# A change to a kernel

A Trainium2 kernel in Tile for eight cores. Each change is traced through the code before it is run; then its result is given, and at the end why.

## The inputs

From the reference program:

~~~python
D_MODEL = 1024
BATCH = 1
SEQ = 256
DEPTH = 2
HEAD_DIM = 64
D_MIX = D_MODEL
DN_HEADS = 6
DN_WIDTH = DN_HEADS * HEAD_DIM
FX_HEADS = 6
FX_WIDTH = FX_HEADS * HEAD_DIM
POOL_GROUPS = 4
POOL_WIDTH = D_MIX - DN_WIDTH - FX_WIDTH
POOL_GROUP_DIM = POOL_WIDTH // POOL_GROUPS
POOL_WINDOWS = (2, 4, 8, 16)
CONV_WIDTH = 4
DN_CHUNK = 64
FX_BLOCK = 128
D_FF = 2816
N_EXPERTS = 8
TOP_K = 2
D_FF_EXPERT = 1536
N_DENSE = (DEPTH + 1) // 2
N_MOE = DEPTH // 2
EPS = 1e-6
N_IN = 4 * DN_WIDTH + 2 * DN_HEADS + 3 * FX_WIDTH + FX_HEADS + POOL_WIDTH
kernel_name = 'hybrid_deltanet_fox_pool_moe'
F32 = jnp.float32
_drawn_inputs = setup_float32
def setup_float32(seed: int = 0) -> dict:
    key = jax.random.key(0)
    ks = list(jax.random.split(key, 32))
    counter = [0]
    def nk():
        counter[0] += 1
        return ks[counter[0] - 1]
    def nrm(shape, scale):
        return scale * jax.random.normal(nk(), shape, F32)
    def gain(shape):
        return 1.0 + nrm(shape, 0.05)
    L = DEPTH
    x = nrm((BATCH, SEQ, D_MODEL), 1.0)
    norm1 = gain((L, D_MODEL))
    w_in = nrm((L, D_MODEL, N_IN), D_MODEL ** -0.5)
    dn_conv = nrm((L, CONV_WIDTH, 3 * DN_WIDTH), CONV_WIDTH ** -0.5)
    dn_a_log = jnp.log(jax.random.uniform(nk(), (L, DN_HEADS), F32, 1.0, 16.0))
    dt0 = jnp.exp(jax.random.uniform(nk(), (L, DN_HEADS), F32, math.log(1e-3), math.log(1e-1)))
    dn_dt_bias = dt0 + jnp.log(-jnp.expm1(-dt0))
    dn_onorm = gain((L, HEAD_DIM))
    fx_qnorm = gain((L, HEAD_DIM))
    fx_knorm = gain((L, HEAD_DIM))
    fx_f_bias = 2.0 + nrm((L, FX_HEADS), 0.5)
    pool_w = nrm((L, POOL_GROUPS, POOL_GROUP_DIM, POOL_GROUP_DIM), POOL_GROUP_DIM ** -0.5)
    pool_scale = 1.0 + nrm((L, POOL_WIDTH), 0.1)
    w_out = nrm((L, D_MIX, D_MODEL), 0.5 * D_MIX ** -0.5)
    norm2 = gain((L, D_MODEL))
    ffn_gate = nrm((N_DENSE, D_MODEL, D_FF), D_MODEL ** -0.5)
    ffn_up = nrm((N_DENSE, D_MODEL, D_FF), D_MODEL ** -0.5)
    ffn_down = nrm((N_DENSE, D_FF, D_MODEL), 0.5 * D_FF ** -0.5)
    router = nrm((N_MOE, D_MODEL, N_EXPERTS), D_MODEL ** -0.5)
    moe_gate = nrm((N_MOE, N_EXPERTS, D_MODEL, D_FF_EXPERT), D_MODEL ** -0.5)
    moe_up = nrm((N_MOE, N_EXPERTS, D_MODEL, D_FF_EXPERT), D_MODEL ** -0.5)
    moe_down = nrm((N_MOE, N_EXPERTS, D_FF_EXPERT, D_MODEL), 0.5 * D_FF_EXPERT ** -0.5)
    return {'x': x, 'norm1': norm1, 'w_in': w_in, 'dn_conv': dn_conv, 'dn_a_log': dn_a_log,
            'dn_dt_bias': dn_dt_bias, 'dn_onorm': dn_onorm, 'fx_qnorm': fx_qnorm, 'fx_knorm': fx_knorm,
            'fx_f_bias': fx_f_bias, 'pool_w': pool_w, 'pool_scale': pool_scale, 'w_out': w_out,
            'norm2': norm2, 'ffn_gate': ffn_gate, 'ffn_up': ffn_up, 'ffn_down': ffn_down,
            'router': router, 'moe_gate': moe_gate, 'moe_up': moe_up, 'moe_down': moe_down}
def setup_float32(seed=0):
    import zlib
    import numpy as np
    out = dict(_drawn_inputs(seed))
    spreads = {}
    factors = {'fx_qnorm': 3.781, 'fx_knorm': 3.669}
    for name, (base, spread) in spreads.items():
        noise = np.random.default_rng([zlib.crc32(name.encode()), seed]).standard_normal(out[name].shape)
        drawn = base * np.exp(spread * noise) if base else spread * noise
        out[name] = __import__('jax').numpy.asarray(drawn.astype(out[name].dtype))
    for name, factor in factors.items():
        out[name] = (out[name] * factor).astype(out[name].dtype)
    return out
def setup_inputs():
    return {k: jnp.asarray(v).astype(jnp.bfloat16) for k, v in setup_float32(0).items()}
~~~

## The kernel

This version passes the check below. Parts that the changes do not touch are left out, as marked.

~~~python
import contextlib
import concourse.bass as bass
from concourse import mybir
F32 = mybir.dt.float32
BF = mybir.dt.bfloat16
I32 = mybir.dt.int32
AF = mybir.ActivationFunctionType
OP = mybir.AluOpType
AX = mybir.AxisListType
ET = mybir.EngineType
GROUPS = [list(range(8))]
AX8 = ("core_a", "core_b", "hbm")
EPS = 1e-6
NEG = -1.0e30
CLAMP = 40.0
LNEXP = "natural_log_exp_and_others"
def input_shard_spec():
    return {
        "w_out": (None, None, AX8),
        "ffn_gate": (None, None, AX8),
        "ffn_up": (None, None, AX8),
        "ffn_down": (None, AX8, None),
        "router": (None, AX8, None),
        "moe_gate": (None, AX8, None, None),
        "moe_up": (None, AX8, None, None),
        "moe_down": (None, AX8, None, None),
    }
def kernel(tc, ins, outs):
    nc = tc.nc
    with (
        tc.sbuf_pool(name="const", bufs=1) as cp,
        tc.sbuf_pool(name="work", bufs=1) as wp,
        tc.psum_pool(name="psum", bufs=2) as pp,
        nc.allow_low_precision("bf16 operands with fp32 accumulation"),
    ):
        with tc.manual_schedule(engines={ET.PE, ET.Activation, ET.DVE, ET.Pool}):
            _body(tc, nc, ins, outs[0], cp, wp, pp)
def _body(tc, nc, ins, out, cp, wp, pp):
    V, A, G, PE, SP = nc.vector, nc.scalar, nc.gpsimd, nc.tensor, nc.sync
    mm = PE.matmul
    def ct(shape, dt, name):
        return cp.tile(shape, dt, name=name)
    def wt(shape, dt, name, bufs=1):
        return wp.tile(shape, dt, name=name, tag=name, bufs=bufs)
    def ps(tag, shape, dt=F32):
        return pp.tile(shape, dt, name="ps_" + tag, tag=tag, bufs=1 if tag in ("c0", "c1") else 2)
    def rng(v, lo, hi):
        return nc.s_assert_within(v, lo, hi, skip_runtime_bounds_check_because="function of the core index in range(8)")
    def off(eng):
        pid = eng.partition_id()
        is6 = rng(eng.snap((pid * 43) >> 8), 0, 1)
        is7 = rng(eng.snap((pid + 1) >> 3), 0, 1)
        h = rng(eng.snap(pid - is6 - is7), 0, 5)
        return pid, is6, is7, h
    def spin(n, rhs=None, tag="pj"):
        w = 512 if rhs is None else 256
        p = ps(tag, [128, 512])
        for i in range(n):
            mm(p[:, 0:w], lhsT=warm[:, 0:128], rhs=warm[:] if rhs is None else rhs,
               start=True, stop=True)
    D = slice(0, 64)
    H = slice(64, 128)
    warm = ct([128, 512], BF, "warm")
    V.memset(warm[:], 0.0)
    pidv, is6v, is7v, hv = off(V)
    stg0 = ct([8, 128], BF, "stg0")
    A.dma_start(out=stg0[:], in_=ins["norm1"][0].rearrange("(k p) -> k p", p=128))
    A.preload_act_table_set(LNEXP)
    xtok = cp.tile([128, 2, 1024], BF, name="xtok", tag="ag", bufs=3)
# ... lines 70 to 73 left out
    for l in range(2):
        W3.append(cp.tile([128, 8, 3, 128], BF, name=f"W3_{l}", tag=f"W3_{l}"))
# ... lines 76 to 78 left out
    def load_wab(l, e):
        e.dma_start(out=wab[:, l, :, 0:12], in_=wv[l][:, :, 1536:1548])
        e.dma_start(out=wab[:, l, :, 12:18], in_=wv[l][:, :, 2700:2706])
    load_wab(0, A)
    stga = ct([24, 384], BF, "stga")
    A.dma_start(out=stga[:], in_=ins["dn_conv"].rearrange("l t (b c) -> (l t b) c", b=3))
    pb3 = ct([70, 3, 12], BF, "pb3")
    def load_pb3():
      for j, nm in enumerate(("dn_dt_bias", "dn_a_log", "fx_f_bias")):
        SP.dma_start(out=pb3[64:70, j, :], in_=ins[nm].rearrange("l h -> (l h)").unsqueeze(0).to_broadcast([6, 12]))
    pid, is6, is7, h = off(SP)
    def load_w3(l, b):
        if b == 0:
            o1 = h * 64 + is6 * (2706 - 320) + is7 * 128
            o2 = h * 64 + 1548 + is6 * (2770 - 1868) + is7 * 128
        else:
            o1 = h * 64 + 384 * b
            o2 = h * 64 + 1548 + 384 * b
        SP.dma_start(out=W3[l][:, :, b, 0:64], in_=wv[l][:, :, bass.ds(rng(SP.snap(o1), 0, 2898), 64)])
        SP.dma_start(out=W3[l][:, :, b, 64:128], in_=wv[l][:, :, bass.ds(rng(SP.snap(o2), 0, 2898), 64)])
    def load_w4(l):
        SP.dma_start(out=W4[l][:, :, 0:64], in_=wv[l][:, :, bass.ds(h * 64 + 1152, 64)])
# ... lines 101 to 119 left out
    def load_wo(l):
        wo = ins["w_out"][l]
        SP.dma_start(out=Wo[l][0:64, 0:6, 0:128], in_=wo[0:384, :].rearrange("(k p) c -> p k c", p=64))
        SP.dma_start(out=Wo[l][64:128, 0:6, 0:128], in_=wo[384:768, :].rearrange("(k p) c -> p k c", p=64))
        SP.dma_start(out=Wo[l][:, 6:8, 0:128], in_=wo[768:1024, :].rearrange("(k p) c -> p k c", p=128))
# ... lines 125 to 145 left out
    def load_moe(k):
        SP.dma_start(out=Mg[:, k:k + 2, :], in_=mg[:, k:k + 2, :])
        SP.dma_start(out=Mu[:, k:k + 2, :], in_=mu[:, k:k + 2, :])
    def load_moe_mid():
        V.memset(Mg[0:1, 2:6:2, 0:1], 0.0)
        V.memset(Mu[0:1, 2:6:2, 0:1], 0.0)
        load_moe(2)
        load_moe(4)
    def load_moe_rest():
        V.memset(Mg[0:1, 0:8:6, 0:1], 0.0)
        V.memset(Mu[0:1, 0:8:6, 0:1], 0.0)
        V.memset(Md[0:1, 0:8:4, 0:1], 0.0)
        for k in (0, 6):
            load_moe(k)
        for k in (0, 4):
            SP.dma_start(out=Md[:, k:k + 4, :], in_=md[:, k:k + 4, :])
    def load_moe_last():
        V.memset(Md[0:1, 8, 0:1], 0.0)
        SP.dma_start(out=Md[:, 8:12, :], in_=md[:, 8:12, :])
    spin(5)
    io_i = ct([128, 128], F32, "io_i")
    G.iota(io_i[:], pattern=[[1, 128]], base=0, channel_multiplier=0, allow_small_or_imprecise_dtypes=True)
    io_p = ct([128, 1], I32, "io_p")
    G.iota(io_p[:], pattern=[[0, 1]], base=0, channel_multiplier=1)
    epst = ct([128, 1], F32, "epst")
    G.memset(epst[:], EPS)
    R = slice(64, 70)
    clampt = ct([128, 1], F32, "clampt")
    G.memset(clampt[:], CLAMP)
    e6 = ct([70, 6], F32, "e6")
    G.memset(e6[R, :], 1.0)
    G.affine_select(out=e6[R, :], in_=e6[R, :], pattern=[[-1, 6]], compare_op=OP.is_equal,
                    fill=0.0, base=0, channel_multiplier=1)
    keep = ct([70, 256], BF, "keep")
    G.memset(keep[R, :], 1.0)
    TLF = ct([128, 128], F32, "TLF")
# ... lines 182 to 201 left out
    G.memset(tab[64:128, 4, 7:8], 16.0)
    bd = ct([128, 128], BF, "bd")
    G.memset(bd[:], 0.0)
    G.memset(bd[0:64, 0:64], 1.0)
    G.memset(bd[64:128, 64:128], 1.0 / 64)
    pwb = ct([128, 2, 128], BF, "pwb")
    U = ct([128, 2, 128], BF, "U")
# ... lines 209 to 215 left out
    V.tensor_copy(io_pf[:], io_p[:])
    ident = ct([128, 128], BF, "ident")
    V.tensor_scalar(ident[:], io_i[:], io_pf[:], None, OP.is_equal)
    identf = ct([128, 128], F32, "identf")
    V.tensor_scalar(identf[:], io_i[:], io_pf[:], None, OP.is_equal)
    jb = ct([128, 8], I32, "jb")
    jf = ct([128, 8], F32, "jf")
    for i, sh in enumerate((1, 4)):
        V.tensor_scalar(jb[:, i:i + 1], io_p[:], sh, None, OP.arith_shift_right)
    V.tensor_copy(jf[:, 0:2], jb[:, 0:2])
    def rsqrt(o, i, scale=1.0, post=-0.5):
        A.activation(o, i, AF.Ln, bias=epst[0:o.shape[0], :], scale=scale)
        A.activation(o, o, AF.Exp, scale=post)
    xT0 = cp.tile([128, 8, 256], BF, name="xT0", tag="ag", bufs=3)
    lmask = ct([128, 3, 128], BF, "lmask")
    for i, b in enumerate((2, 16)):
        vi = wt([128, 128], F32, "vi", 2)
        G.iota(vi[:], pattern=[[1, 128 // b], [0, b]], base=0, channel_multiplier=0,
               allow_small_or_imprecise_dtypes=True)
        G.tensor_scalar(lmask[:, 2 - 2 * i, :], vi[:], jf[:, i:i + 1], None, OP.is_equal)
    gT = ct([128, 8], F32, "gT")
    pg0 = ps("pj", [128, 8], BF)
    PE.transpose(pg0[:], stg0[:], ident[0:8, 0:8])
    V.tensor_copy(gT[:], pg0[:])
    junk = cp.tile([128, 8, 128], BF, name="junk", tag="agh", bufs=4)
    ss0 = ct([128, 2], F32, "ss0")
    for b in range(2):
        A.activation(junk[:].rearrange("p a b -> p (a b)"), xtok[:, b, :], AF.Square, accum_out=ss0[:, b:b + 1])
    rsqrt(ss0[:], ss0[:], 1.0 / 1024)
    stgA = ct([24, 64], BF, "stgA")
    for q, tag in enumerate(("c0", "c1", "fx", "pj")):
        if q == 2:
            V.tensor_copy(stgA[:], stga[:, bass.ds(hv * 64, 64)])
        px = ps(tag, [128, 2, 256], BF)
        for b in range(2):
# ... lines 251 to 253 left out
        for k in range(2):
# ... lines 255 to 257 left out
            else:
                A.activation(xT0[:, kk, :], px[:, k, :], AF.Copy, scale=gT[:, kk:kk + 1])
    def w4_cols(l):
        for j, (c0, s0) in enumerate(((hv, 0), (hv + 6, 1), (hv + 12, 2))):
            V.tensor_copy(W4[l][:, :, 64 + s0:70:3], wab[:, l, :, bass.ds(c0, 1)].to_broadcast([128, 8, 2]))
    cdiag = ct([64, 24, 128], BF, "cdiag")
# ... lines 264 to 266 left out
    def conv_cols():
        p = ps("sx", [64, 24], BF)
        PE.transpose(p[:], stgA[:], ident[0:24, 0:24])
        return p
    def conv_diags(l):
        for b in (1, 0, 2):
            conv_diag(l, b)
    def conv_diag(l, b):
        r = b * 8 + l * 4
        t = l * 12 + b
        c0 = 64 if b == 2 else 0
        G.tensor_tensor(cdiag[:, r:r + 4, c0:c0 + 64], ident[0:64, 0:64].unsqueeze(1).to_broadcast([64, 4, 64]),
                        sA_[:, t:t + 10:3].unsqueeze(2).to_broadcast([64, 4, 64]), OP.mult)
    pcc = conv_cols()
    spin(2)
    dg = wt([128, 2, 128], F32, "dg")
    for b in range(2):
# ... lines 284 to 287 left out
    def ecol(i):
        return e6[R, i:i + 1]
    rc_ = ct([70, 18], F32, "rc_")
    def rcol(i):
        return rc_[R, i:i + 1]
    V.tensor_tensor(rcol(0), ecol(0), ecol(3), OP.add)
    V.tensor_tensor(rcol(1), ecol(1), ecol(4), OP.add)
    V.tensor_scalar(rcol(2), rcol(0), 2.0, -1.0, OP.mult, OP.add)
    V.tensor_scalar(rcol(3), rcol(1), -1.0, 1.0, OP.mult, OP.add)
    V.scalar_tensor_tensor(rcol(10), ecol(2), -1.0, ecol(5), OP.mult, OP.subtract)
    V.tensor_scalar(rcol(8), ecol(0), -1.0, None, OP.mult)
    V.tensor_copy(rcol(9), ecol(3))
    V.tensor_tensor(rcol(15), ecol(3), ecol(4), OP.add)
    V.tensor_scalar(bcol[R, :], ecol(4), -1.0, None, OP.mult)
    fb = ct([70, 1], F32, "fb")
    V.tensor_tensor(fb[R, :], ecol(5), ecol(4), OP.subtract)
    mP = ct([128, 128], BF, "mP")
    mF = ct([128, 128], BF, "mF")
    sel = ct([128, 5], F32, "sel")
    hsel = sel[:, 0:1]
    psel = ct([128, 1], F32, "psel")
    nhsel = ct([128, 1], F32, "nhsel")
    def scan_consts():
        V.tensor_scalar(mP[:], io_i[:], io_pf[:], NEG, OP.is_lt, OP.mult)
        V.tensor_scalar(keep[R, :], keep[R, :], rcol(3), None, OP.mult)
    def sel_consts():
        V.tensor_copy(sel[:], tab[:, :, bass.ds(pidv, 1)].rearrange("p a o -> p (a o)"))
    def attn_consts():
        V.tensor_scalar(psel[:], hsel, -1.0, 1.0, OP.mult, OP.add)
        V.tensor_scalar(nhsel[:], hsel, -0.5, None, OP.mult)
        V.tensor_scalar(mF[:], io_i[:], io_pf[:], NEG, OP.is_gt, OP.mult)
    def more_consts():
        V.tensor_scalar(TLF[R, :], TLF[R, :], ecol(5), None, OP.mult)
    pr0 = ps("fx", [128, 256])
    for b in range(2):
        mm(pr0[:, 128 * b:128 * b + 128], lhsT=onesr[:], rhs=dg[:, b, :], start=True, stop=True)
    r0 = wt([128, 256], F32, "r")
    A.copy(r0[:], pr0[:])
    def first_r():
        return r0
    win = sel[:, 4:5]
    ic16 = ct([128, 16], F32, "ic16")
    pt6 = ct([70, 6], F32, "pt6")
    ea = ct([70, 2], F32, "ea")
    def head_params():
        V.tensor_copy(pt6[R, :], pb3[R, :, :].rearrange("p j (l h) -> p (j l) h", l=2)[:, :, bass.ds(hv, 1)].rearrange("p a o -> p (a o)"))
        V.tensor_scalar(rc_[R, 4:6], pt6[R, 0:2], rcol(0), None, OP.mult)
        V.scalar_tensor_tensor(rc_[R, 4:6], pt6[R, 4:6], rcol(10), rc_[R, 4:6], OP.mult, OP.add)
        A.activation(ea[R, :], pt6[R, 2:4], AF.Exp)
    def counts():
        V.tensor_scalar(ic16[:], io_i[:, 0:16], 1.0, win, OP.add, OP.min)
        V.reciprocal(ic16[:], ic16[:])
    def rscales(l):
        G.tensor_scalar(rcol(11 + l), ea[R, l:l + 1], ecol(0), -1.0, OP.mult, OP.mult)
        G.tensor_scalar(rcol(6 + l), ea[R, l:l + 1], ecol(3), -1.0, OP.mult, OP.mult)
        G.tensor_tensor(rcol(6 + l), rcol(6 + l), fb[R, :], OP.add)
        G.tensor_tensor(rcol(16 + l), rcol(6 + l), rcol(15), OP.mult)
    def masks():
        G.tensor_tensor(lmask[:, 1, :], lmask[:, 0, :], lmask[:, 2, :], OP.subtract)
        same16 = wt([128, 128], BF, "same16")
        upper = wt([128, 128], BF, "upper")
        G.tensor_copy(same16[:], lmask[:, 0, :])
        G.tensor_tensor(lmask[:, 0, :], ident[:], lmask[:, 2, :], OP.subtract)
        G.tensor_scalar(upper[:], io_i[:], io_pf[:], None, OP.is_gt)
        G.tensor_tensor(lmask[:, 0, :], lmask[:, 0, :], upper[:], OP.mult)
        G.tensor_scalar(lmask[:, 2, :], same16[:], -1.0, 1.0, OP.mult, OP.add)
    sT = ct([128, 12], F32, "sT")
    pls_ = ct([128, 2], F32, "pls_")
    scol = ct([128, 2], F32, "scol")
    onq = ct([64, 2], F32, "onq")
    res0 = ct([128, 256], F32, "res0")
    def late_params():
        p = ps("sx", [128, 12], BF)
        PE.transpose(p[:], stag[0:12, :], ident[0:12, 0:12])
        A.copy(sT[:], p[:])
        G.tensor_scalar(sT[:, 0:2], sT[:, 0:2], 0.125, None, OP.mult)
        G.tensor_scalar(onq[:], sT[0:64, 4:6], hsel[0:64, :], None, OP.mult)
        G.tensor_scalar(pls_[:], sT[:, 6:8], psel[:], None, OP.mult)
        G.tensor_scalar(scol[:], pls_[:], hsel, None, OP.add)
        for part, c0 in ((D, 0), (H, 64)):
            G.tensor_tensor(pwb[part, :, c0:c0 + 64], pw0[part], psel[part, :].unsqueeze(2).to_broadcast([64, 2, 64]),
                            OP.mult)
    def residual():
        pidp = PE.partition_id()
        pr = ps("c0", [128, 256])
        for b in range(2):
            mm(pr[:, b * 128:(b + 1) * 128], lhsT=xtok[:, b, bass.ds(pidp * 128, 128)], rhs=ident[:],
               start=True, stop=True)
        A.copy(res0[:], pr[:])
# ... lines 377 to 379 left out
    RI = ct([128, 144], F32, "RI")
# ... lines 381 to 384 left out
    def moe_consts():
        G.tensor_scalar(io1[:], io_i[:], 1.0, None, OP.add)
        G.tensor_scalar(tri[:], io_i[:], io_pf[:], None, OP.is_ge)
        G.memset(onesb[:], 1.0)
        G.memset(RI[:, 136:144], 0.0)
        G.tensor_copy(RI[:, 0:128], identf[:])
        G.tensor_tensor(Wr, Wrb[:], sT[:, 11:12].to_broadcast([128, 8]), OP.mult)
        G.tensor_copy(Wr2[:, 0:8], Wr)
        G.tensor_tensor(Wr2[:, 8:16], Wr, Wr2[:, 0:8], OP.subtract)
    def transpose_wo():
        for q in range(2):
            p = ps("pj", [128, 4, 128], BF)
            for k in range(4):
                PE.transpose(p[:, k, :], Wo[1][:, 4 * q + k, 0:128], ident[:])
            (A.copy if q else V.tensor_copy)(WoT[:, 4 * q:4 * q + 4, :], p[:])
    def router_image():
        p = ps("sx", [128, 8, 16])
        for k in range(8):
            mm(p[:, k, :], lhsT=WoT[:, k, :], rhs=Wr2[:], start=True, stop=True)
        V.tensor_reduce(Mr[:], p[:].rearrange("p k (a e) -> p k e a", a=2), AX.X, OP.add)
        V.tensor_copy(Wo[1][:, :, 128:136], Mr[:])
        V.tensor_tensor(Wo[1][:, :, 136:144], Mr[:], Wo[1][:, :, 128:136], OP.subtract)
    def exchange(sends, name):
        with multi([d for d, *_ in sends]) as send:
            for d, src, kind, pat in sends:
                send(d, src, kind, pat)
# ... lines 411 to 414 left out
            def send(d, src, kind, pat):
                sem = sems.pop(0)
                inc = cc.remote_dma_broadcast_einops(d[:], src, remote_sem=sem, **{kind: pat})
                pend.append((sem, inc, d))
            def wait():
                for sem, inc, d in pend:
                    cc.wait_inc(sem, inc, acquire=[d[:]])
                pend.clear()
# ... lines 423 to 425 left out
    def agtile(name):
        return cp.tile([128, 8, 256], BF, name=name, tag="ag", bufs=3)
    def allgather(src, name):
        dst = agtile(name)
        exchange([(dst, src, "repeat", "R p f -> S p R f")], name)
        return dst
    th = [slice(0, 128), slice(128, 256)]
    def times_g(res, gcol):
        rg = wt([128, 256], F32, "rg")
        V.tensor_scalar(rg[:], res[:], gcol, None, OP.mult)
        return rg
    def share_x(parts_, res, rg, gcol, rname, name, side=None):
# ... lines 438 to 441 left out
        for b in range(2):
            q = parts_(b)
            V.scalar_tensor_tensor(xs[:, th[b]], q[:], gcol, rg[:, th[b]], OP.mult, OP.add)
            V.tensor_tensor(nres[:, th[b]], q[:], res[:, th[b]], OP.add)
            A.activation(sq[:, th[b]], nres[:, th[b]], AF.Square)
        mm(p[:], lhsT=ones16[:], rhs=sq[:], start=True, stop=True)
        ssr = wt([16, 256], BF, "ssr")
        V.tensor_copy(ssr[:], p[:])
        if side:
            side()
        spin(2 if side else 3)
        spin(8, xs[:])
        dst = agtile(name)
        ssa = wt([128, 256], BF, "ssa")
        exchange([(dst, xs[:], "repeat", "R p f -> S p R f"),
                  (ssa, ssr[:], "repeat", "R p f -> S (R p) f")], name)
        return nres, dst, ssa
    def row_rms(ssa):
        p = ps("fx", [128, 256])
        mm(p[:], lhsT=onesh[:], rhs=ssa[:], start=True, stop=True)
        r = wt([128, 256], F32, "r")
        rsqrt(r[:], p[:])
        return r
    JB = ((0, 256, 0), (256, 128, 128))
    def mixer(l, xT, rfun, side=None):
        pad = wt([128, 3, 260], BF, "pad")
        G.memset(pad[:, :, 0:4], 0.0)
        t4 = wt([70, 256], F32, "t4")
        rx = wt([70, 257], F32, "rx")
        G.memset(rx[R, 256:257], 0.0)
        ra = wt([70, 256], F32, "ra")
        sz = wt([64, 256], F32, "sz")
        gz = wt([64, 256], F32, "gz")
        qk = wt([128, 2, 256], BF, "qk")
        vT = wt([128, 256], BF, "vT")
        val = wt([70, 256], F32, "val")
        XR, XL, XLb = (xrow[:, i, :] for i in range(3))
        pj = {}
        def proj(b, tag):
            pj[b] = ps(tag, [128, 256])
            for k in range(8):
                mm(pj[b][:], lhsT=W3[l][:, k, b, :], rhs=xT[:, k, :], start=(k == 0), stop=(k == 7))
        def scaled(b):
            V.tensor_tensor(pad[:, b, 4:260], pj[b][:], r[:], OP.mult)
        pc = {}
        sk = wt([64, 256], F32, "sk")
        sq = wt([128, 256], F32, "sq")
        def conv(b, tag):
            m = 64 if b == 1 else 128
            pc[b] = pc[0] if b == 2 else ps(tag, [m, 256])
            for tau in range(4):
                mm(pc[b][:], lhsT=cdiag[:, b * 8 + l * 4 + tau, 0:m], rhs=pad[D, b, 1 + tau:257 + tau],
                   start=(tau == 0 and b < 2), stop=(tau == 3 and b > 0))
        def sig(t, i, src=None):
            A.activation(t, t if src is None else src, AF.Ln if i == 1 else AF.Exp, **(
                dict(bias=1.0) if i == 1 else dict(scale=-1.0)))
        def clamped(t, b):
            V.tensor_scalar(t, pc[b][:], -CLAMP, None, OP.max)
        if l:
            load_moe_rest()
        pj[1] = ps("pj", [128, 256])
        for k in range(8):
            if l and k == 2:
                r = rfun()
            mm(pj[1][:], lhsT=W3[l][:, k, 1, :], rhs=xT[:, k, :], start=(k == 0), stop=(k == 7))
        if l == 0:
            r = rfun()
        if l == 0:
            head_params()
        scaled(1)
        G.tensor_copy(qk[H, 1, :], pad[H, 1, 4:260])
        if l == 0:
            conv_diag(0, 0)
            rscales(0)
            conv_diag(0, 2)
            scan_consts()
        p4 = ps("pj", [70, 256])
        for k in range(8):
            mm(p4[:], lhsT=W4[l][:, k, :], rhs=xT[:, k, :], start=(k == 0), stop=(k == 7))
        V.tensor_tensor(t4[:], p4[:], r[0:70, :], OP.mult)
        G.tensor_scalar(sz[:], t4[D, :], -CLAMP, None, OP.max)
        ra_ops = [(lambda: A.activation(ra[R, :], t4[R, :], AF.Abs, scale=rcol(2), bias=rcol(4 + l))),
                  (lambda: A.activation(ra[R, :], ra[R, :], AF.Exp, scale=-1.0)),
                  (lambda: A.activation(ra[R, :], ra[R, :], AF.Ln, bias=1.0))]
        conv(1, "fx")
        if l == 0:
            sel_consts()
        clamped(sk[:], 1)
        V.tensor_scalar(rx[R, 0:256], t4[R, :], rcol(2), rcol(4 + l), OP.mult, OP.add)
        for i, f in enumerate(ra_ops):
            f()
            sig(sk[:], i)
        for i in range(3):
            sig(sz[:], i)
        proj(0, "c0")
        if l == 0:
            masks()
            attn_consts()
        scaled(0)
        if l == 0:
            more_consts()
        proj(2, "c1")
        conv(0, "sx")
        if l == 0:
            late_params()
        sqk = wt([128, 2, 256], BF, "sqk")
        rn = wt([128, 2, 256], F32, "rn")
        qn = wt([128, 2, 256], BF, "qn")
        V.scalar_tensor_tensor(rx[R, 0:256], rx[R, 0:256], 0.0, ra[R, :], OP.max, OP.add)
        V.tensor_tensor(qk[D, 1, :], sk[:], pc[1][:], OP.mult)
        V.tensor_tensor_scan(val[R, :], keep[R, :], rx[R, 0:256], 0.0, OP.mult, OP.add)
        V.tensor_tensor(sqk[:, 1, :], qk[:, 1, :], qk[:, 1, :], OP.mult)
        e1 = wt([128, 2], F32, "e1")
        px = ps("fx", [128, 4])
        for j in range(2):
            mm(px[:, j:j + 1], lhsT=rx[R, 1 + 128 * j:129 + 128 * j], rhs=rcol(16 + l), start=True, stop=True)
        spin(1, tag="c0")
        pn1 = ps("pj", [128, 256])
        mm(pn1[:], lhsT=bd[:], rhs=sqk[:, 1, :], start=True, stop=True)
        for j in range(2):
            mm(px[:, 2 + j:3 + j], lhsT=rx[R, 128 * j:128 * j + 128], rhs=bcol[R, :], start=True, stop=True)
        rsqrt(rn[:, 1, :], pn1[:])
        A.activation(e1[:], px[:, 0:2], AF.Exp)
        beta = wt([128, 2], F32, "beta")
        A.activation(beta[:], px[:, 2:4], AF.Exp)
        G.tensor_copy(qk[H, 0, :], pad[H, 0, 4:260])
        A.activation(XL[R, :], val[R, :], AF.Identity, scale=rcol(11 + l), bias=rcol(9))
        V.tensor_scalar(XR[R, :], val[R, :], rcol(6 + l), rcol(8), OP.mult, OP.add)
        V.tensor_scalar(XLb[R, :], val[R, :], rcol(11 + l), rcol(15), OP.mult, OP.add)
        scaled(2)
        if l == 0:
            counts()
        V.scalar_tensor_tensor(qn[:, 1, :], qk[:, 1, :], sT[:, 2 + l:3 + l], rn[:, 1, :], OP.mult, OP.mult)
        Z = 16
        xp = wt([128, Z + 256], F32, "xp")
        G.memset(xp[:, 0:Z], 0.0)
        G.tensor_copy(xp[:, Z:], pad[:, 0, 4:260])
        sA = wt([128, Z + 256], F32, "sA")
        tA = wt([128, Z + 256], F32, "tA")
        G.memset(sA[:, 0:1], 0.0)
        G.tensor_tensor(sA[:, 1:], xp[:, 1:], xp[:, 0:Z + 255], OP.add)
        for w, c in ((2, 1), (4, 2), (8, 3)):
            G.tensor_tensor(tA[:, w:], sA[:, 0:Z + 256 - w], sel[:, c:c + 1].to_broadcast([128, Z + 256 - w]), OP.mult)
            G.tensor_tensor(sA[:, w:], sA[:, w:], tA[:, w:], OP.add)
        def expo_mat(x_, lhs, js=(0, 1)):
            for j in js:
                c0, n, i0 = JB[j]
                mm(x_[:, c0:c0 + n], lhsT=lhs[:, 128 * j:128 * j + 128], rhs=XR[:, i0:i0 + n], start=True, stop=False)
                mm(x_[:, c0:c0 + 128], lhsT=ident[:], rhs=mP[:], start=False, stop=True)
        EP = wt([128, 384], BF, "EP")
        EU = wt([128, 512], BF, "EU")
        XU = ps("c0", [128, 512])
        mm(XU[:, 0:128], lhsT=XR[:, 0:128], rhs=XLb[:, 0:128], start=True, stop=False)
        mm(XU[:, 0:128], lhsT=ident[:], rhs=mF[:], start=False, stop=True)
        mm(XU[:, 128:384], lhsT=XR[:, 128:256], rhs=XLb[:], start=True, stop=False)
        mm(XU[:, 256:384], lhsT=ident[:], rhs=mF[:], start=False, stop=True)
        A.activation(EU[:, 0:384], XU[:, 0:384], AF.Exp)
        spin(1, warm[:, 0:256], tag="c1")
        KK = ps("pj", [128, 512])
        mm(KK[:, 0:128], lhsT=qn[D, 1, 0:128], rhs=qn[D, 1, 0:128], start=True, stop=True)
        mm(KK[:, 128:384], lhsT=qn[D, 1, 128:256], rhs=qn[D, 1, :], start=True, stop=True)
        conv(2, "fx")
        XP = ps("fx", [128, 512])
        expo_mat(XP, XL, (0,))
        def diag(t):
            return t.rearrange("p (a b) -> p a b", a=2)[:, :, 0:128]
        def lm(i):
            return lmask[:, i, :].unsqueeze(1).to_broadcast([128, 2, 128])
        K0 = wt([128, 2, 128], BF, "K0")
        K1 = wt([128, 2, 128], BF, "K1")
        Sl0 = wt([128, 2, 128], BF, "Sl0")
        L1 = wt([128, 2, 128], BF, "L1")
        RH = wt([128, 2, 320], BF, "RH")
        L10 = RH[:, 1, 192:320]
        V.tensor_tensor(K0[:], diag(KK[:]), lm(0), OP.mult)
        V.scalar_tensor_tensor(K1[:], diag(KK[:]), -1.0, lm(1), OP.mult, OP.mult)
        for d in range(2):
            A.activation(Sl0[:, d, :], K0[:, d, :], AF.Copy, scale=e1[:, d:d + 1])
        A.activation(sq[:], pc[0][:], AF.Relu, bias=clampt[:])
        A.activation(sq[:], sq[:], AF.Exp, scale=-1.0, bias=clampt[:])
        V.tensor_tensor(L1[:], diag(EU[:]), K1[:], OP.mult)
        S = wt([128, 2, 128], BF, "S")
        G.tensor_tensor(sA[:, Z:Z + 16], sA[:, Z:Z + 16], ic16[:], OP.mult)
        G.tensor_tensor(sA[:, Z + 16:], sA[:, Z + 16:], ic16[:, 15:16].to_broadcast([128, 240]), OP.mult)
        yp = wt([128, 256], BF, "yp")
        G.tensor_tensor(yp[:], sA[:, Z:], xp[:, Z:], OP.subtract)
        G.tensor_tensor(gz[:], sz[:], t4[D, :], OP.mult)
        G.tensor_scalar(gz[:], gz[:], onq[:, l:l + 1], pls_[D, l:l + 1], OP.mult, OP.add)
        if l == 0:
            rscales(1)
        PT = wt([128, 2, 256], BF, "PT")
        pe = wt([128, 2, 256], BF, "pe")
        nmx = wt([128, 2], F32, "nmx")
        rs = wt([128, 2], F32, "rs")
        rd = wt([128, 2, 128], BF, "rd")
        FT = wt([128, 3, 128], BF, "FT")
        snd = wt([128, 256], BF, "snd")
        sc = [None, None]
        st = {}
        def forget(qb, c0):
            if c0 == 0:
                sc[qb] = ps("sx", [128, 256])
            last = c0 == 128 * qb
            mm(sc[qb][:, c0:c0 + 128], lhsT=TLF[:], rhs=XR[:, c0:c0 + 128], start=(c0 == 0), stop=False)
            if last:
                mm(sc[qb][:, c0:c0 + 128], lhsT=ident[:], rhs=mF[:], start=False, stop=False)
        def scores(qb):
            n = 128 * (qb + 1)
            mm(sc[qb][:, 0:n], lhsT=qn[H, 0, 128 * qb:128 * qb + 128], rhs=qn[H, 1, 0:n], start=False, stop=True)
        def rowmax(qb):
            n = 128 * (qb + 1)
            V.tensor_reduce(nmx[:, qb:qb + 1], sc[qb][:, 0:n], AX.X, OP.max, negate=True)
        def expo(qb):
            n = 128 * (qb + 1)
            A.activation(pe[:, qb, 0:n], sc[qb][:, 0:n], AF.Exp, bias=nmx[:, qb:qb + 1], accum_out=rs[:, qb:qb + 1])
        def norm(qb):
            V.reciprocal(rs[:, qb:qb + 1], rs[:, qb:qb + 1])
            if qb:
                A.activation(rd[:, qb, :], ident[:], AF.Copy, scale=rs[:, qb:qb + 1])
            else:
                V.tensor_scalar(rd[:, qb, :], ident[:], rs[:, qb:qb + 1], None, OP.mult)
        def after_a1():
            sig(sq[:], 1)
            sig(sq[:], 2)
            V.scalar_tensor_tensor(S[:], diag(KK[:]), -1.0, diag(EU[:]), OP.mult, OP.mult)
            V.tensor_tensor(RH[:, :, 0:128], S[:], lm(2), OP.mult)
            V.scalar_tensor_tensor(L10, KK[:, 128:256], -1.0, EU[:, 128:256], OP.mult, OP.mult)
            expo_mat(XP, XL, (1,))
        def after_b1():
            V.tensor_tensor(vT[H], sq[H], pc[0][H], OP.mult)
            V.tensor_tensor(qk[D, 0, :], sq[D], pc[0][D], OP.mult)
        def after_c1():
            ptv = ps("pj", [128, 2, 128], BF)
            for j in range(2):
                PE.transpose(ptv[:, j, 0:64], vT[H, 128 * j:128 * j + 128], ident[H, H])
            for j in range(2):
                PE.transpose(ptv[:, j, 64:128], pad[H, 2, 4 + 128 * j:132 + 128 * j], ident[H, H])
            st["ptv"] = ptv
            V.tensor_tensor(sqk[:, 0, :], qk[:, 0, :], qk[:, 0, :], OP.mult)
            V.tensor_scalar(RH[:, 0, 128:192], ptv[:, 0, 0:64], beta[:, 0:1], hsel, OP.mult, OP.mult)
        def after_d1():
            V.tensor_scalar(RH[:, 1, 128:192], st["ptv"][:, 1, 0:64], beta[:, 1:2], hsel, OP.mult, OP.mult)
            pn0 = ps("pj", [128, 256])
            mm(pn0[:], lhsT=bd[:], rhs=sqk[:, 0, :], start=True, stop=True)
            rsqrt(rn[:, 0, :], pn0[:])
            forget(1, 0)
        def after_a2():
            A.activation(EP[:], XP[:, 0:384], AF.Exp)
            V.tensor_scalar(Vf[:, :, 64:128], st["ptv"][:, :, 64:128], hsel, None, OP.mult)
            V.scalar_tensor_tensor(qn[:, 0, :], qk[:, 0, :], sT[:, l:l + 1], rn[:, 0, :], OP.mult, OP.mult)
            forget(1, 128)
            forget(0, 0)
        def after_b2():
            scores(1)
            scores(0)
            rowmax(1)
        def after_c2():
            expo(1)
            QK = ps("pj", [128, 512])
            for j, (c0, n, i0) in enumerate(JB):
                mm(QK[:, c0:c0 + n], lhsT=qn[D, 1, 128 * j:128 * j + 128], rhs=qn[D, 0, i0:i0 + n],
                   start=True, stop=True)
            st["QK"] = QK
            rowmax(0)
        def products():
            expo(0)
            V.tensor_tensor(PT[:, 0, :], st["QK"][:, 0:256], EP[:, 0:256], OP.mult)
            V.tensor_tensor(PT[:, 1, 0:128], st["QK"][:, 256:384], EP[:, 256:384], OP.mult)
            norm(1)
        def pools():
            st["po"] = [ps("pj", [128, 128]) for _ in range(2)]
            st["pf"] = ps("fx", [128, 256])
            for b in range(2):
                mm(st["po"][b][:], lhsT=pwb[:, l, :], rhs=yp[:, th[b]], start=True, stop=False)
            mm(st["pf"][:], lhsT=pwb[:, l, :], rhs=yp[:], start=True, stop=False)
        I_ = ident[:]
        MT, M_ = slice(0, 128), slice(128, 256)
        def stage(build, name, ws, spins=0, n=448):
            out_ = []
            for d, w in enumerate(ws):
                p = ps(f"c{d}", [128, w])
                build(p, d, w)
                t = wt([128, n], BF, f"{name}{d}")
                (V.tensor_copy if d == 0 else A.copy)(t[:, 0:w], p[:])
                out_.append(t)
            for _ in range(spins):
                mm(XP[:, 384:512], lhsT=warm[:, 0:128], rhs=warm[:, 0:128], start=True, stop=True)
            return out_
        def acc(o, *terms):
            for i, (a_, b_) in enumerate(terms):
                mm(o, lhsT=a_, rhs=b_, start=(i == 0), stop=(i == len(terms) - 1))
        def square(t):
            def build(p, d, w):
                z = t[d][:, 256:w]
                acc(p[:, 256:w], (I_, z), (t[d][:, MT], z))
                acc(p[:, M_], (t[d][:, MT], t[d][:, M_]))
                acc(p[:, MT], (t[d][:, M_], t[d][:, MT]))
            return build
        def last_square(t):
            def build(p, d, w):
                z = t[d][:, 256:w + 128]
                acc(p[:, 128:w], (I_, z), (t[d][:, MT], z))
                acc(p[:, MT], (t[d][:, M_], t[d][:, MT]))
            return build
        def first1(p, d, w):
            s0 = Sl0[:, d, :]
            acc(p[:, 256:384], (I_, I_), (s0, I_))
            acc(p[:, M_], (I_, L1[:, d, :]), (s0, L1[:, d, :]))
            acc(p[:, MT], (L1[:, d, :], I_), (L1[:, d, :], s0))
        def final1(p, d, w):
            z = G1[d][:, 128:256]
            acc(p[:], (z, I_), (z, G1[d][:, MT]))
        def first2(p, d, w):
            acc(p[:, 128:w], (T[d][:], RH[:, d, 0:w - 128]))
            acc(p[:, MT], (RH[:, d, 0:128], T[d][:]))
# ... lines 757 to 762 left out
        T = stage(final1, "ed", (128, 128), n=128, spins=1)
# ... lines 764 to 770 left out
        def fox0():
            ppt = ps("fx", [128, 3, 128])
            for i, (qb, k0) in enumerate(((0, 0), (1, 0), (1, 128))):
                mm(ppt[:, i, :], lhsT=pe[:, qb, k0:k0 + 128], rhs=rd[:, qb, :], start=True, stop=True)
            V.tensor_tensor(og[:, th[0]], pos_[0][D], gz[:, th[0]], OP.mult)
            V.tensor_copy(FT[:], ppt[:])
        def fox():
            pf = st["pf"]
            mm(pf[:], lhsT=Vf[:, 0, :], rhs=FT[:, 0:2, :].rearrange("p a b -> p (a b)"), start=False, stop=False)
            mm(pf[:, 128:256], lhsT=Vf[:, 1, :], rhs=FT[:, 2, :], start=False, stop=True)
        y = [G2[d][:, 128:192] for d in range(2)]
        W2 = G2[1][:, 192:320]
        pu = ps("c0", [128, 64])
        acc(pu[:], (I_, y[0]), (G2[0][:, MT], y[0]))
        V.tensor_copy(U[:, 0, 0:64], pu[:])
        pw_ = ps("c1", [128, 192])
        acc(pw_[:, 0:128], (W2, I_), (W2, G2[1][:, MT]))
        mm(pw_[:, 128:192], lhsT=I_, rhs=y[1], start=True, stop=False)
        mm(pw_[:, 128:192], lhsT=G2[1][:, MT], rhs=y[1], start=False, stop=False)
        WT = wt([128, 128], BF, "WT")
        A.copy(WT[:], pw_[:, 0:128])
        products()
        for _ in range(4):
            mm(XP[:, 384:512], lhsT=warm[:, 0:128], rhs=warm[:, 0:128], start=True, stop=True)
        mm(pw_[:, 128:192], lhsT=WT[:], rhs=U[:, 0, 0:64], start=False, stop=True)
        V.tensor_copy(U[:, 1, 0:64], pw_[:, 128:192])
        norm(0)
        pools()
        pos_ = st["po"]
        for b in range(2):
            mm(pos_[b][:], lhsT=U[:, 0, :], rhs=PT[:, 0, th[b]], start=False, stop=(b == 0))
        mm(pos_[1][:], lhsT=U[:, 1, :], rhs=PT[:, 1, 0:128], start=False, stop=True)
        osq = wt([128, 256], BF, "osq")
        og = wt([64, 256], F32, "sk")
        rno = wt([70, 256], F32, "ra")[0:64, :]
        A.activation(osq[:, 0:128], pos_[0][:], AF.Square)
        A.activation(osq[:, 128:256], pos_[1][:], AF.Square)
        fox0()
        pn2 = ps("c0", [128, 256])
        mm(pn2[:, 0:128], lhsT=bd[:], rhs=osq[:, 0:128], start=True, stop=True)
        V.tensor_tensor(og[:, th[1]], pos_[1][D], gz[:, th[1]], OP.mult)
        mm(pn2[:, 128:256], lhsT=bd[:], rhs=osq[:, 128:256], start=True, stop=True)
        fox()
        A.activation(rno[:], pn2[D, :], AF.Ln, bias=epst[0:64], scale=1.0 / 64)
        A.activation(rno[:], rno[:], AF.Exp, scale=nhsel[D, :])
        A.activation(snd[H], st["pf"][H], AF.Copy, scale=scol[H, l:l + 1])
        V.tensor_tensor(snd[D, :], og[:], rno[:], OP.mult)
        spin(6)
        if side:
            side()
        spin(6, snd[:])
        return snd
    def wout(o, b):
        p = ps(("c0", "c1")[b], [128, 128])
        for k in range(8):
            mm(p[:], lhsT=Wo[0][:, k, :], rhs=o[:, k, th[b]], start=(k == 0), stop=(k == 7))
        return p
    snd = mixer(0, xT0, first_r)
    residual()
    rg = times_g(res0, sT[:, 10:11])
    spin(2)
    o = allgather(snd[:], "o0")
    res1, xT, ssa = share_x(lambda b: wout(o, b), res0, rg, sT[:, 10:11], "res1", "xg1")
    moe_consts()
    rg = times_g(res1, sT[:, 9:10])
    hid = wt([128, 3, 256], BF, "hid")
    c0 = 0
    r = None
    for j, n in enumerate((128, 128, 96)):
        pg = ps("pj", [128, 256])
        pu = ps("sx", [128, 256])
        for k in range(8):
# ... lines 843 to 859 left out
    parts = [cp.tile([128, 8, 128], BF, name=f"part{t}", tag="agh", bufs=4) for t in range(2)]
    rcs = [cp.tile([128, 8, 128], BF, name=f"rc0{t}", tag="agh", bufs=4) for t in range(2)]
    pds = {}
    pieces = {(0, 0): (0, 4, "c1"), (0, 1): (4, 2, "fx"), (0, 2): (6, 2, "c0"),
              (1, 0): (0, 4, "pj"), (1, 1): (4, 2, "sx"), (1, 2): (6, 2, "fx")}
    def down(t, i, js):
        c0, n_, tag = pieces[t, i]
        if js[0] == 0:
            pds[t, i] = ps(tag, [128, n_, 128])
        for j in js:
            n = (128, 128, 96)[j]
            for c in range(n_):
                mm(pds[t, i][:, c, :], lhsT=Wd[0:n, j, 128 * (c0 + c):128 * (c0 + c) + 128],
                   rhs=hid[0:n, j, 128 * t:128 * t + 128], start=(j == 0 and c == 0), stop=(j == 2 and c == n_ - 1))
    def emit(t, i):
        c0, n_, _ = pieces[t, i]
        (V.tensor_copy if i == 1 else A.copy)(parts[t][:, c0:c0 + n_, :], pds[t, i][:])
# ... lines 877 to 890 left out
    spin(4, tag="sx")
    def total(t):
        p = ps(("c0", "c1")[t], [128, 128])
        for k in range(8):
            mm(p[:], lhsT=ident[:], rhs=rcs[t][:, k, :], start=(k == 0), stop=(k == 7))
        return p
    res2, xT, ssa = share_x(total, res1, rg, sT[:, 9:10], "res2", "xg2", router_image)
    pts = []
    def router_base():
        for b in range(2):
            pts.append(ps(("c0", "c1")[b], [128, 144]))
            mm(pts[b][:], lhsT=res2[:, th[b]], rhs=RI[:], start=True, stop=False)
    snd = mixer(1, xT, lambda: row_rms(ssa), router_base)
    o = allgather(snd[:], "o1")
    CAP = 96
# ... lines 906 to 918 left out
    x6 = cp.tile([128, 8, 2, 128], BF, name="x6", tag="ag", bufs=3)
# ... lines 920 to 949 left out
    late = cp.tile([128, 8, 3, 128], BF, name="late", tag="W3_0")
# ... lines 951 to 953 left out
    def crowd():
        pc8 = ps("fx", [128, 8])
        for b in range(2):
            mm(pc8[:], lhsT=onesb[:], rhs=in8[:, b, :], start=(b == 0), stop=(b == 1))
        V.tensor_reduce(cntf[:], pc8[0:1, :], AX.X, OP.max)
        V.tensor_copy(cnt[:], cntf[:])
    def gates():
        V.tensor_tensor(d3[:, :, 0:1], mine, m8[:, :, 0:1], OP.subtract)
        V.tensor_tensor(d3[:, :, 1:2], m8[:, :, 1:2], m8[:, :, 0:1], OP.subtract)
        for b in range(2):
            A.activation(d3[:, b, :], d3[:, b, :], AF.Exp, scale=rcl[:, b:b + 1])
        V.tensor_scalar(den[:], d3[:, :, 1:2], 1.0, None, OP.add)
        V.reciprocal(den[:], den[:])
        V.tensor_tensor(gate[:].unsqueeze(2), d3[:, :, 0:1], den[:], OP.mult)
        V.tensor_tensor(gate[:], gate[:], inb[:], OP.mult)
    pga = cp.tile([CAP, 8, 2, 128], BF, name="pga", tag="ag", bufs=3)
    rcs = [cp.tile([CAP, 8, 64], BF, name=f"rc1{h}", tag="agh", bufs=4) for h in range(2)]
    fin = ct([128, 2, 128], BF, "fin")
    fo_t = cp.tile([128, 8, 3, 128], BF, name="fo_t", tag="W3_1")
    fo_f = fo_t[:].rearrange("p a b c -> p (a b c)")
    fos = [fo_f[:, 1024 * b:1024 * b + 1024].rearrange("p (k c) -> p k c", k=8) for b in range(2)]
    def expert(base, send):
        po_ = pcs
        if base:
# ... lines 978 to 987 left out
        pq = [ps(tag, [128, 2, CAP]) for tag in ("pj", "sx", "c0", "c1")]
# ... lines 989 to 1007 left out
            pg = ps("pj", [128, 2, CAP])
# ... lines 1009 to 1039 left out
        po = {(b, h): ps(("pj", "sx")[b], [128, 64]) for b in range(2) for h in range(2)}
# ... lines 1041 to 1050 left out
    def store():
        for b in range(2):
            SP.dma_start(out=out[0, 128 * b:128 * b + 128, :], in_=fos[b][:].rearrange("p k c -> p (k c)"))
# ... lines 1054 to 1061 left out
        for base in (CAP, 2 * CAP):
# ... lines 1063 to 1072 left out
~~~

## The check

Each version is built for the chip and then run in the instruction-level simulator with its race detector on. The run must end, and the outputs must be finite and agree with the reference within bounds. A version can fail by a data race, a semaphore race, a deadlock, NaN or inf, wrong values, a read of memory that it has not written, or a refusal by the build. The simulator fills memory that was never written with NaN and refuses most reads of bytes that still belong to an earlier tile. Tile gives a tile its slot at its first write; tiles of one tag take their slots in the order in which the code first writes them, while other ready work may be reordered; a deadlock over slots is found when the kernel is built.

## Change 1, to the kernel above

~~~diff
--- before.py
+++ after.py
@@ -228,11 +228,12 @@
         A.activation(o, o, AF.Exp, scale=post)
     xT0 = cp.tile([128, 8, 256], BF, name="xT0", tag="ag", bufs=3)
     lmask = ct([128, 3, 128], BF, "lmask")
-    for i, b in enumerate((2, 16)):
-        vi = wt([128, 128], F32, "vi", 2)
-        G.iota(vi[:], pattern=[[1, 128 // b], [0, b]], base=0, channel_multiplier=0,
-               allow_small_or_imprecise_dtypes=True)
-        G.tensor_scalar(lmask[:, 2 - 2 * i, :], vi[:], jf[:, i:i + 1], None, OP.is_equal)
+    def block_masks():
+        for i, b in enumerate((2, 16)):
+            vi = wt([128, 128], F32, "vi", 2)
+            G.iota(vi[:], pattern=[[1, 128 // b], [0, b]], base=0, channel_multiplier=0,
+                   allow_small_or_imprecise_dtypes=True)
+            G.tensor_scalar(lmask[:, 2 - 2 * i, :], vi[:], jf[:, i:i + 1], None, OP.is_equal)
     gT = ct([128, 8], F32, "gT")
     pg0 = ps("pj", [128, 8], BF)
     PE.transpose(pg0[:], stg0[:], ident[0:8, 0:8])
@@ -469,6 +470,8 @@
         t4 = wt([70, 256], F32, "t4")
         rx = wt([70, 257], F32, "rx")
         G.memset(rx[R, 256:257], 0.0)
+        if l == 0:
+            block_masks()
         ra = wt([70, 256], F32, "ra")
         sz = wt([64, 256], F32, "sz")
         gz = wt([64, 256], F32, "gz")
@@ -519,27 +522,21 @@
         for k in range(8):
             mm(p4[:], lhsT=W4[l][:, k, :], rhs=xT[:, k, :], start=(k == 0), stop=(k == 7))
         V.tensor_tensor(t4[:], p4[:], r[0:70, :], OP.mult)
-        G.tensor_scalar(sz[:], t4[D, :], -CLAMP, None, OP.max)
-        ra_ops = [(lambda: A.activation(ra[R, :], t4[R, :], AF.Abs, scale=rcol(2), bias=rcol(4 + l))),
-                  (lambda: A.activation(ra[R, :], ra[R, :], AF.Exp, scale=-1.0)),
-                  (lambda: A.activation(ra[R, :], ra[R, :], AF.Ln, bias=1.0))]
         conv(1, "fx")
         if l == 0:
             sel_consts()
+        A.activation(ra[R, :], t4[R, :], AF.Abs, scale=rcol(2), bias=rcol(4 + l))
         clamped(sk[:], 1)
         V.tensor_scalar(rx[R, 0:256], t4[R, :], rcol(2), rcol(4 + l), OP.mult, OP.add)
-        for i, f in enumerate(ra_ops):
-            f()
+        for i in range(3):
             sig(sk[:], i)
-        for i in range(3):
-            sig(sz[:], i)
+        A.activation(ra[R, :], ra[R, :], AF.Exp, scale=-1.0)
+        A.activation(ra[R, :], ra[R, :], AF.Ln, bias=1.0)
         proj(0, "c0")
         if l == 0:
             masks()
-            attn_consts()
+        G.tensor_scalar(sz[:], t4[D, :], -CLAMP, None, OP.max)
         scaled(0)
-        if l == 0:
-            more_consts()
         proj(2, "c1")
         conv(0, "sx")
         if l == 0:
@@ -547,17 +544,19 @@
         sqk = wt([128, 2, 256], BF, "sqk")
         rn = wt([128, 2, 256], F32, "rn")
         qn = wt([128, 2, 256], BF, "qn")
+        V.tensor_tensor(qk[D, 1, :], sk[:], pc[1][:], OP.mult)
+        V.tensor_tensor(sqk[:, 1, :], qk[:, 1, :], qk[:, 1, :], OP.mult)
         V.scalar_tensor_tensor(rx[R, 0:256], rx[R, 0:256], 0.0, ra[R, :], OP.max, OP.add)
-        V.tensor_tensor(qk[D, 1, :], sk[:], pc[1][:], OP.mult)
         V.tensor_tensor_scan(val[R, :], keep[R, :], rx[R, 0:256], 0.0, OP.mult, OP.add)
-        V.tensor_tensor(sqk[:, 1, :], qk[:, 1, :], qk[:, 1, :], OP.mult)
+        if l == 0:
+            attn_consts()
+        pn1 = ps("pj", [128, 256])
+        mm(pn1[:], lhsT=bd[:], rhs=sqk[:, 1, :], start=True, stop=True)
+        spin(1, tag="c0")
         e1 = wt([128, 2], F32, "e1")
         px = ps("fx", [128, 4])
         for j in range(2):
             mm(px[:, j:j + 1], lhsT=rx[R, 1 + 128 * j:129 + 128 * j], rhs=rcol(16 + l), start=True, stop=True)
-        spin(1, tag="c0")
-        pn1 = ps("pj", [128, 256])
-        mm(pn1[:], lhsT=bd[:], rhs=sqk[:, 1, :], start=True, stop=True)
         for j in range(2):
             mm(px[:, 2 + j:3 + j], lhsT=rx[R, 128 * j:128 * j + 128], rhs=bcol[R, :], start=True, stop=True)
         rsqrt(rn[:, 1, :], pn1[:])
@@ -568,10 +567,8 @@
         A.activation(XL[R, :], val[R, :], AF.Identity, scale=rcol(11 + l), bias=rcol(9))
         V.tensor_scalar(XR[R, :], val[R, :], rcol(6 + l), rcol(8), OP.mult, OP.add)
         V.tensor_scalar(XLb[R, :], val[R, :], rcol(11 + l), rcol(15), OP.mult, OP.add)
+        V.scalar_tensor_tensor(qn[:, 1, :], qk[:, 1, :], sT[:, 2 + l:3 + l], rn[:, 1, :], OP.mult, OP.mult)
         scaled(2)
-        if l == 0:
-            counts()
-        V.scalar_tensor_tensor(qn[:, 1, :], qk[:, 1, :], sT[:, 2 + l:3 + l], rn[:, 1, :], OP.mult, OP.mult)
         Z = 16
         xp = wt([128, Z + 256], F32, "xp")
         G.memset(xp[:, 0:Z], 0.0)
@@ -593,10 +590,10 @@
         XU = ps("c0", [128, 512])
         mm(XU[:, 0:128], lhsT=XR[:, 0:128], rhs=XLb[:, 0:128], start=True, stop=False)
         mm(XU[:, 0:128], lhsT=ident[:], rhs=mF[:], start=False, stop=True)
-        mm(XU[:, 128:384], lhsT=XR[:, 128:256], rhs=XLb[:], start=True, stop=False)
+        mm(XU[:, 256:384], lhsT=XR[:, 128:256], rhs=XLb[:, 128:256], start=True, stop=False)
         mm(XU[:, 256:384], lhsT=ident[:], rhs=mF[:], start=False, stop=True)
+        mm(XU[:, 128:256], lhsT=XR[:, 128:256], rhs=XLb[:, 0:128], start=True, stop=True)
         A.activation(EU[:, 0:384], XU[:, 0:384], AF.Exp)
-        spin(1, warm[:, 0:256], tag="c1")
         KK = ps("pj", [128, 512])
         mm(KK[:, 0:128], lhsT=qn[D, 1, 0:128], rhs=qn[D, 1, 0:128], start=True, stop=True)
         mm(KK[:, 128:384], lhsT=qn[D, 1, 128:256], rhs=qn[D, 1, :], start=True, stop=True)
@@ -608,27 +605,25 @@
         def lm(i):
             return lmask[:, i, :].unsqueeze(1).to_broadcast([128, 2, 128])
         K0 = wt([128, 2, 128], BF, "K0")
-        K1 = wt([128, 2, 128], BF, "K1")
         Sl0 = wt([128, 2, 128], BF, "Sl0")
         L1 = wt([128, 2, 128], BF, "L1")
         RH = wt([128, 2, 320], BF, "RH")
         L10 = RH[:, 1, 192:320]
         V.tensor_tensor(K0[:], diag(KK[:]), lm(0), OP.mult)
-        V.scalar_tensor_tensor(K1[:], diag(KK[:]), -1.0, lm(1), OP.mult, OP.mult)
         for d in range(2):
             A.activation(Sl0[:, d, :], K0[:, d, :], AF.Copy, scale=e1[:, d:d + 1])
         A.activation(sq[:], pc[0][:], AF.Relu, bias=clampt[:])
         A.activation(sq[:], sq[:], AF.Exp, scale=-1.0, bias=clampt[:])
-        V.tensor_tensor(L1[:], diag(EU[:]), K1[:], OP.mult)
         S = wt([128, 2, 128], BF, "S")
+        V.scalar_tensor_tensor(S[:], diag(KK[:]), -1.0, diag(EU[:]), OP.mult, OP.mult)
+        V.tensor_tensor(L1[:], S[:], lm(1), OP.mult)
+        if l == 0:
+            counts()
+            more_consts()
         G.tensor_tensor(sA[:, Z:Z + 16], sA[:, Z:Z + 16], ic16[:], OP.mult)
         G.tensor_tensor(sA[:, Z + 16:], sA[:, Z + 16:], ic16[:, 15:16].to_broadcast([128, 240]), OP.mult)
         yp = wt([128, 256], BF, "yp")
         G.tensor_tensor(yp[:], sA[:, Z:], xp[:, Z:], OP.subtract)
-        G.tensor_tensor(gz[:], sz[:], t4[D, :], OP.mult)
-        G.tensor_scalar(gz[:], gz[:], onq[:, l:l + 1], pls_[D, l:l + 1], OP.mult, OP.add)
-        if l == 0:
-            rscales(1)
         PT = wt([128, 2, 256], BF, "PT")
         pe = wt([128, 2, 256], BF, "pe")
         nmx = wt([128, 2], F32, "nmx")
@@ -663,14 +658,15 @@
         def after_a1():
             sig(sq[:], 1)
             sig(sq[:], 2)
-            V.scalar_tensor_tensor(S[:], diag(KK[:]), -1.0, diag(EU[:]), OP.mult, OP.mult)
             V.tensor_tensor(RH[:, :, 0:128], S[:], lm(2), OP.mult)
             V.scalar_tensor_tensor(L10, KK[:, 128:256], -1.0, EU[:, 128:256], OP.mult, OP.mult)
             expo_mat(XP, XL, (1,))
         def after_b1():
+            sig(sz[:], 0)
             V.tensor_tensor(vT[H], sq[H], pc[0][H], OP.mult)
             V.tensor_tensor(qk[D, 0, :], sq[D], pc[0][D], OP.mult)
         def after_c1():
+            sig(sz[:], 1)
             ptv = ps("pj", [128, 2, 128], BF)
             for j in range(2):
                 PE.transpose(ptv[:, j, 0:64], vT[H, 128 * j:128 * j + 128], ident[H, H])
@@ -684,6 +680,7 @@
             pn0 = ps("pj", [128, 256])
             mm(pn0[:], lhsT=bd[:], rhs=sqk[:, 0, :], start=True, stop=True)
             rsqrt(rn[:, 0, :], pn0[:])
+            sig(sz[:], 2)
             forget(1, 0)
         def after_a2():
             A.activation(EP[:], XP[:, 0:384], AF.Exp)
@@ -691,6 +688,10 @@
             V.scalar_tensor_tensor(qn[:, 0, :], qk[:, 0, :], sT[:, l:l + 1], rn[:, 0, :], OP.mult, OP.mult)
             forget(1, 128)
             forget(0, 0)
+            G.tensor_tensor(gz[:], sz[:], t4[D, :], OP.mult)
+            G.tensor_scalar(gz[:], gz[:], onq[:, l:l + 1], pls_[D, l:l + 1], OP.mult, OP.add)
+            if l == 0:
+                rscales(1)
         def after_b2():
             scores(1)
             scores(0)
~~~

### Trace

1. Hunks, in the diff's order.
- The `lmask` loop becomes `block_masks()`, which touches `vi` (tag of 2 slots) and `lmask[:, 2]`, `lmask[:, 0]`.
- `mixer` calls `block_masks()` when `l == 0`, after the `rx` memset.
- The `sz` clamp moves behind `masks()`, and `ra_ops` is unrolled. The three `sig(sz[:], i)` leave. `attn_consts()` leaves its place beside `masks()`, and `more_consts()` leaves its place after `scaled(0)`.
- The `qk`/`sqk` products go ahead of the `rx` update. `attn_consts()` returns after the scan. `pn1` (tag pj) goes ahead of the c0 spin and `px` (tag fx).
- `qn[:, 1, :]` goes ahead of `scaled(2)`, and `counts()` leaves.
- `XU` (one c0 bank) gets its second row block as two groups, and the c1 spin leaves.
- `K1` goes. `S` is computed early and `L1 = S * lm(1)`. `counts()` and `more_consts()` return here. The `gz` pair and `rscales(1)` leave.
- `after_a1` loses `S`. `after_b1`, `after_c1` and `after_d1` gain the `sz` activations. `after_a2` gains `gz` and `rscales(1)`.

2. `block_masks`: does anything read `lmask` before it? The printed readers are `masks()` and `lm(i)`, both inside `mixer`. Trip i=0 has b=2, a pattern of 64 by 2, `jf[:, 0:1]`, and writes `lmask[:, 2]`. Trip i=1 has b=16, 8 by 16, `jf[:, 1:2]`, and writes `lmask[:, 0]`. `V.tensor_copy(jf[:, 0:2], jb[:, 0:2])` has been issued by then. `masks()` comes after on the same queue, and writes `lmask[:, 1]` before altering `lmask[:, 0]`. The mask values are unchanged.

3. `ra` and `sk`: the Abs reads `t4[R, :]`, `rcol(2)` and `rcol(4 + l)`. The last is written in `head_params`, which still precedes `scaled(1)`. The Exp and the Ln on `ra` follow the Abs, and the `rx` update that reads `ra` is later still. The `sk` chain keeps its three steps in order. Closed.

4. `attn_consts()`: its body writes three tiles, `V.tensor_scalar(psel[:], hsel, -1.0, 1.0, OP.mult, OP.add)`, then `nhsel`, then `mF`. Who reads each between the old place and the new one?
- `mF` is read first by the `XU` matmuls, after the new place.
- `nhsel` is read near the end, in `A.activation(rno[:], rno[:], AF.Exp, scale=nhsel[D, :])`, also after.
- `psel` is read in `late_params()`: `G.tensor_scalar(pls_[:], sT[:, 6:8], psel[:], None, OP.mult)`, and again by the two `pwb` products with `psel[part, :]`.

5. Where does `late_params()` stand for l = 0? The new text reads in this order: `proj(0, "c0")`, `masks()`, the `sz` clamp, `scaled(0)`, `proj(2, "c1")`, `conv(0, "sx")`, `late_params()`, the `qk` and `sqk` products, the `rx` update, the scan, and then `attn_consts()`. In the version before, `attn_consts()` stood beside `masks()`, ahead of `late_params()`. So the Pool reads of `psel` are now traced before its write.

6. Could another writer supply `psel`? It comes from `psel = ct([128, 1], F32, "psel")`, which only declares it. The single printed write is the one in `attn_consts`. Some setup lines are left out, and nothing printed suggests that they write it. `sel_consts()` fills `sel`, hence `hsel`, but not `psel`. The reader is in the l = 0 pass only, so no earlier layer wrote the tile.

7. Could semaphores repair the order? Dependencies are tracked from the access history in traced order. A read with no earlier write has no producer to wait for, and the later VectorE write is ordered after the read as a write-after-read. Pool is also among the engines with a manual schedule. The read therefore meets bytes never written under that tile, on every schedule. If it were let through, NaN would enter `pls_`, `scol` and `pwb`, and from there `gz`, `snd` and the pool product. The refusal at the read comes earlier than any of those values.

8. Is there a wait cycle on top? VectorE's `attn_consts` would wait for Pool's reads in `late_params`. Those wait for `sT`, which ScalarE copies from a TensorE transpose, and for `hsel`. None of these needs a VectorE instruction behind the scan. No cycle follows from the printed lines.

9. PSUM order: `pn1` before `px` changes no order within a tag. On pj the order is still `pj[1]`, `p4`, `pn1`, `KK`. On c0 the spin still sits between `proj(0)` and `XU`. The c1 spin drops out with nothing reading it. Closed.

10. `XU`: does a new start spoil an open group? Columns 0:128 finish, then 256:384 start and take the `mF` term, then 128:256 are written by one matmul with start and stop. The Trainium skill's PSUM page says that `first_mm` clears the bits of the bank and not its data, so the finished groups keep their sums. The operands match the old wide product: `XLb[:, 0:128]` to 128:256, and `XLb[:, 128:256]` to 256:384.

11. `S` and `L1`: `diag` of a 512-wide tile gives columns 0:128 and 256:384, all written in `EU[:, 0:384]`. `S` reads one PSUM operand, `KK`. `L1` now rounds S to bf16 and multiplies by the mask, the same product up to rounding. `RH` and `L10` in `after_a1` still find `S`, `KK` and `EU`.

12. `sz` and `gz`: the stage lines that call the `after_*` functions are left out. Their data force b1, c1, d1, a2: `qk` is written in b1, squared in c1, normalised in d1 and scaled in a2. So `sig` steps 0, 1 and 2 run in order before `gz`, and `gz` is first read in `fox0`. `t4` is still live.

13. `counts()` needs `sel`, and precedes the Pool read of `ic16`. `more_consts()` precedes `forget(1, 0)` in `after_d1`, which reads `TLF`. `rscales(1)` writes columns 7, 12 and 17, needed only in layer 1. All three close.

14. Weighing: one fault stands, and it is certain in the order traced. `late_params()` reads `psel` on Pool before `attn_consts()` has written it. The other moves hold. The forecast is a failure as a read of never-written memory. NaN downstream is the second way the same fault could show itself, and a refusal by the builder the third.

Verdict before the run: it reads memory that it has not written, or goes out of bounds (chance of passing: 4 in 100).

### Result

The version read memory that it had not written, or went out of bounds.

~~~text
concourse.bass_interp.WorkerFailure: Worker process crashed during simulation: 1 (exit code 1), 2 (exit code 1), 3 (exit code 1), 4 (exit code 1), 5 (exit code 1), 6 (exit code 1), 7 (exit code 1), 8 (exit code 1)
Worker 1 raised RuntimeError: Attempt to read data for sbuf tensor psel_317 (id: 64) accessed memory that's uninitialized
(The other workers' errors are in this exception's `raised`, and on stderr.)
~~~

## Trying a fix

Steps 4 to 6 found this fault. The uninitialized sbuf tensor `psel_317` is the `psel` that `late_params()` reads before the moved `attn_consts()` writes it. A repair must write `psel` before that call; moving its line alone leaves `nhsel` and `mF` deferred, as intended.

~~~diff
--- before.py
+++ after.py
@@ -315,5 +315,4 @@
         V.tensor_copy(sel[:], tab[:, :, bass.ds(pidv, 1)].rearrange("p a o -> p (a o)"))
     def attn_consts():
-        V.tensor_scalar(psel[:], hsel, -1.0, 1.0, OP.mult, OP.add)
         V.tensor_scalar(nhsel[:], hsel, -0.5, None, OP.mult)
         V.tensor_scalar(mF[:], io_i[:], io_pf[:], NEG, OP.is_gt, OP.mult)
@@ -541,4 +540,5 @@
         conv(0, "sx")
         if l == 0:
+            V.tensor_scalar(psel[:], hsel, -1.0, 1.0, OP.mult, OP.add)
             late_params()
         sqk = wt([128, 2, 256], BF, "sqk")
~~~

The `psel` write now stands after `sel_consts()`, which fills `hsel`, and before every printed Pool read of `psel`, so those reads have a producer to wait for. The line adds no tile and waits for nothing in `late_params()`, so no slot or wait cycle is added. The remaining risk is a second fault behind the first, most likely in the left-out stage lines or in the moved `sz` and `gz` work; steps 9 to 13 found none. Chance of passing: 89 in 100.

The patched version passed the check.

The run confirms that writing `psel` ahead of `late_params()` is enough for the check; the patched version was not run on a chip. The patch cures the fault and leaves the `nhsel` and `mF` writes late. It gives up only the deferral of the `psel` write, one small VectorE instruction. `sel_consts()`, right after the write of `sel`, was another place for it.

## Why change 1 failed

Tile takes dependencies from the access history in traced order, so a read with no earlier write has no producer to wait for, and the later write is ordered behind the read. Before the change the call of `attn_consts()` beside `masks()` put the write of `psel` ahead of its reads in `late_params()`.

By the code, a chip would be harmed too: `late_params()` would use whatever bytes the tile held, and `pls_`, `scol` and `pwb` would be wrong unless those bytes happened to hold the right values. Not run.

The trace in hindsight. The forecast was right. Steps 4 and 5 decided it: they listed the readers of the three tiles that `attn_consts()` writes and found `late_params()` between the old and the new place of the call. Step 7 drew the consequence that the message confirms. Step 6 leaned on left-out setup lines not writing `psel`, and step 12 inferred the call order of the `after_*` functions from their data; the message settles the first. The closures in steps 2, 3 and 10 to 13 were not settled by the failing run, which stopped at `psel`. The patched version, which moves only the `psel` write, passed with those hunks in place, though no run tested one of them alone.

To carry over. When a call to a helper that writes several constants is moved later, list every tile the helper writes and find the first reader of each between the old and the new place, including readers inside other helpers such as `late_params()`.
